# A change to a kernel

A Trainium2 kernel in raw Bass for eight cores. Each change is traced through the code before it is run; then its result is given, and at the end why.

## The inputs

From the reference program:

~~~python
D_MODEL = 1024
BATCH = 8
SEQ = 2048
DEPTH = 1
DEC_BATCH = 128
DEC_SEQ = 8
PAST_LEN = 16384
PAGE_SIZE = 128
D_MIX = D_MODEL
D_REC = D_MIX // 2
D_CONV = D_MIX - D_REC
H_REC = 4
DK = D_REC // H_REC
DV = D_REC // H_REC
CONV_W = 3
D_FF = 4 * D_MODEL
CHUNK = 64
N_MOD = 6
N_IN = 4 * D_REC + 3 * D_CONV
SPLITS = (D_REC, 2 * D_REC, 3 * D_REC, 4 * D_REC,
          4 * D_REC + D_CONV, 4 * D_REC + 2 * D_CONV)
EPS = 1e-6
kernel_name = "hymba_hgrn2_shortconv_adaln_step"
def setup_inputs(seed: int = 0) -> dict:
    key = jax.random.key(seed)
    ks = jax.random.split(key, 16)
    f32 = jnp.float32
    nrm = lambda k, shp, s: jax.random.normal(k, shp, f32) * s
    return {
        "x_prompt": nrm(ks[0], (BATCH, SEQ, D_MODEL), 1.0),
        "x_sample": nrm(ks[1], (DEC_BATCH, DEC_SEQ, D_MODEL), 1.0),
        "state_rec": nrm(ks[2], (DEPTH, DEC_BATCH, H_REC, DK, DV), 1.0),
        "state_conv": nrm(ks[3], (DEPTH, DEC_BATCH, CONV_W - 1, D_CONV), 1.0),
        "c_prompt": nrm(ks[4], (BATCH, D_MODEL), 1.0),
        "c_sample": nrm(ks[5], (DEC_BATCH, D_MODEL), 1.0),
        "lower_bounds": nrm(ks[6], (DEPTH + 1, D_REC), 0.1),
        "w_ada": nrm(ks[7], (DEPTH, D_MODEL, N_MOD * D_MODEL), 0.5 * D_MODEL ** -0.5),
        "b_ada": nrm(ks[8], (DEPTH, N_MOD * D_MODEL), 0.02),
        "w_in": nrm(ks[9], (DEPTH, D_MODEL, N_IN), D_MODEL ** -0.5),
        "w_conv": nrm(ks[10], (DEPTH, CONV_W, D_CONV), CONV_W ** -0.5),
        "g_onorm": 1.0 + nrm(ks[11], (DEPTH, D_REC), 0.02),
        "w_out": nrm(ks[12], (DEPTH, D_MIX, D_MODEL), D_MIX ** -0.5),
        "w_up": nrm(ks[13], (DEPTH, D_MODEL, D_FF), D_MODEL ** -0.5),
        "w_down": nrm(ks[14], (DEPTH, D_FF, D_MODEL), D_FF ** -0.5),
        "g_final": 1.0 + nrm(ks[15], (D_MODEL,), 0.02),
    }
~~~

## The kernel

This version passes the check below. Parts that the changes do not touch are left out, as marked.

~~~python
import heapq
import math
from contextlib import ExitStack
import numpy as np
import concourse.bass as bass
import concourse.mybir as mybir
from concourse.ap import AP
from concourse.bass_utils import run_bass_kernel_spmd
F32 = mybir.dt.float32
BF16 = mybir.dt.bfloat16
ALU = mybir.AluOpType
AF = mybir.ActivationFunctionType
EPS = 1e-6
NCORES = 8
CR8, NCF = 4, 20
CI, CM64, CM8, NCD, CO, CS64, CS8, NCB_ = 0, 128, 256, 384, 384, 512, 1024, 1536
ENGS = ["pe", "act", "dve", "pool", "sp"]
class Buf:
    __slots__ = ("name", "w", "r", "rng", "group", "ov", "dram", "sub", "old")
    def __init__(self, name, rng=None, group=None):
        self.name = name
        self.w = None
        self.r = []
        self.rng = rng
        self.group = group
        self.ov = None
        self.sub = {}
        self.old = []
    def renew(self):
        self.r, self.sub, self.old = [], {}, [o for o in self.all() if o is not None]
    def all(self):
        return self.old + [self.w] + self.r + [o for w, r in self.sub.values() for o in [w] + r]
# ... lines 33 to 35 left out
class Prog:
    DMA_BW = 330.0
    HW_SHARE = 0.15
    SWDGE_DEPTH = 6
    LAT = {"pe": 200.0, "act": 180.0, "dve": 180.0, "pool": 200.0, "sp": 60.0}
    OWN = 190.0
    PE_SLACK = 300.0
    DMA_SLACK = 4000.0
    POOL_SLACK = 3000.0
    BANKS = ["B%d" % i for i in range(8)]
    CAPS = {"G": (2, 4), "M": (1, 2), "N": (0, 1), "U": (2, 3), "O": (1, 2), "D": (0, 1), "P": (0, 2), "X": (0, 8), "Y": (0, 1)}
    FIFO = "PXUN"
    def __init__(self, nc):
        self.nc = nc
        self.ops = []
        self.bufs = {}
        self.chans = {}
        self.base = 0
        self.swdge = []
        self.tenants = []
        self.vb_of = {}
    def bank(self, cls):
        k = len(self.tenants)
        name = "%s~%d" % (cls, k)
        self.bufs[name] = Buf(name)
        self.tenants.append((cls, name))
        self.vb_of[name] = k
        return k, name
    def buf(self, name, rng=None, group=None):
        assert name not in self.bufs, name
        x = self.bufs[name] = Buf(name, rng, group)
        return x
    def b(self, name):
        x = self.bufs.get(name)
        if x is None:
            x = self.bufs[name] = Buf(name)
        return x
    def overlaps(self, x):
        if x.ov is None:
            x.ov = []
            if x.rng is not None:
                for y in self.bufs.values():
                    if y is not x and y.rng is not None and y.rng[0] < x.rng[1] and x.rng[0] < y.rng[1]:
                        if x.group is None or x.group != y.group:
                            x.ov.append(y)
        return x.ov
    def op(self, eng, fn, r=(), w=(), cost=100.0, dma=None, prio=None):
        o = Op()
        o.eng, o.fn, o.cost, o.dma = eng, fn, cost, dma
        o.idx = len(self.ops)
        o.prio = self.base + o.idx if prio is None else prio
        o.signal = False
        o.slack = 0.0
        reads = [(self.b(x.split("#")[0]), x.partition("#")[2]) for x in r]
        writes = [(self.b(x.split("#")[0]), x.partition("#")[2]) for x in w]
        preds = {}
        def add(d, raw):
            if d is None or d is o:
                return
            preds[d.idx] = preds.get(d.idx, False) or raw
        for x, s in reads:
            if s:
                add(x.sub[s][0] if s in x.sub and x.sub[s][0] is not None else x.w, True)
            else:
                add(x.w, True)
                for p, _ in x.sub.values():
                    add(p, True)
        for x, s in writes:
            if s:
                p, q = x.sub.get(s, (None, []))
                for d in x.old + [x.w, p] + x.r + q:
                    add(d, False)
            else:
                for d in x.all():
                    add(d, False)
            for y in self.overlaps(x):
                for d in y.all():
                    add(d, False)
        o.preds = [(self.ops[i], raw) for i, raw in preds.items()]
        o.vbs = sorted({self.vb_of[x.name] for x, _ in reads + writes if x.name in self.vb_of})
        o.wn = w[0] if w else "-"
        o.chan = None
        if dma is not None and eng == "pool":
            if len(self.swdge) >= self.SWDGE_DEPTH:
                o.preds.append((self.swdge[-self.SWDGE_DEPTH], True))
            self.swdge.append(o)
        if dma is not None:
            key = eng + ((":in:" + writes[0][0].name) if (writes and (writes[0][0].rng is not None or not reads)) else (":out:" + reads[0][0].name))
            o.chan = key
            self.chans.setdefault(key, 0)
            self.chans[key] += 1
            o.chn = self.chans[key]
        for x, s in writes:
            if s:
                x.sub[s] = (o, [])
            else:
                x.w, x.r, x.sub, x.old = o, [], {}, []
        for x, s in reads:
            if (x, s) not in writes and (x, "") not in writes:
                if s:
                    x.sub.setdefault(s, (None, []))[1].append(o)
                else:
                    x.r.append(o)
        self.ops.append(o)
        return o
    def schedule(self):
        ops = self.ops
        succ = [[] for _ in ops]
        for o in ops:
            o.nleft = len(o.preds)
            o.est = 0.0
            for d, raw in o.preds:
                succ[d.idx].append(o)
        ready = {e: [] for e in ENGS}
        late = {e: [] for e in ENGS}
        busy = {e: False for e in ENGS}
        order = {e: [] for e in ENGS}
        queue = {"pool": [], "sp": [], "act": []}
        ev = []
        left = [0] * len(self.tenants)
        members = [[] for _ in self.tenants]
        for o in ops:
            for v in o.vbs:
                left[v] += 1
# ... lines 160 to 162 left out
        count = {c: 0 for c in self.CAPS}
        turn = {c: [v for v in reversed(range(len(self.tenants))) if self.tenants[v][0] == c] for c in self.CAPS}
        last_in = {}
        follow = []
        def room(o):
            for v in o.vbs:
                if home[v] is None:
                    c = self.tenants[v][0]
                    if c in self.FIFO and v != turn[c][len(turn[c]) - 1]:
                        return False
                    spare = len(idle) - sum(max(0, min(lo - count[k], len(turn[k]))) for k, (lo, hi) in self.CAPS.items() if k != c)
                    if count[c] >= self.CAPS[c][1] or (spare <= 0 if count[c] >= self.CAPS[c][0] else not idle):
                        return False
            return True
        def settle(o):
            for v in o.vbs:
                if home[v] is None:
                    home[v] = idle.pop(0)
                    turn[self.tenants[v][0]].remove(v)
                    count[self.tenants[v][0]] += 1
                    for d in members[last_in[home[v]]] if home[v] in last_in else ():
                        follow.append((o.idx, d.idx))
                    last_in[home[v]] = v
        S = {"seq": 0, "tq": 0.0, "win": 0, "wbusy": 0.0, "cold": True}
        def push(t, kind, o):
            S["seq"] += 1
            heapq.heappush(ev, (t, S["seq"], kind, o))
        def rates():
            hw = [k for k in ("sp", "act") if queue[k]]
            if queue["pool"]:
                r = {k: self.HW_SHARE / len(hw) for k in hw}
                r["pool"] = 1.0 - (self.HW_SHARE if hw else 0.0)
                return r
            return {k: 1.0 / len(hw) for k in hw}
        def next_fluid():
            r = rates()
            return S["tq"] + min(queue[k][0][1] / v for k, v in r.items()) if r else None
        def advance(to):
            while S["tq"] < to - 1e-9:
                r = rates()
                if not r:
                    S["tq"] = to
                    return
# ... lines 206 to 214 left out
            def roll(to):
                while (S["win"] + 1) * 3413.0 <= to:
                    S["cold"] = S["wbusy"] < 0.5 * 3413.0
                    S["wbusy"] = 0.0
                    S["win"] += 1
# ... lines 220 to 312 left out
    def ordered(self, plan):
        for i, d in plan[2]:
            self.ops[i].preds.append((self.ops[d], False))
        return {e: [self.ops[i] for i in plan[1][e]] for e in ENGS}
    def emit(self, plan):
# ... lines 318 to 372 left out
        with ExitStack() as es:
            esem = {e: es.enter_context(nc.semaphore("sem_" + e)) for e in ["pe", "act", "dve", "pool"]}
            csem = {}
            for i, c in enumerate(self.chans):
                csem[c] = es.enter_context(nc.semaphore("ch%d" % i))
# ... lines 378 to 384 left out
            def run(e, h):
                for o in order[e]:
                    for key, (val, d) in need_of[o.idx].items():
                        if d.chan is not None:
                            h.wait_ge(csem[key], val * 16)
                        else:
                            h.wait_ge(esem[key], d.cnt)
                    ins = o.fn(h)
                    if o.chan is not None:
# ... lines 394 to 400 left out
            def _(t):
                run("pe", t)
            @block.scalar
            def _(t):
                run("act", t)
            @block.vector
            def _(t):
                run("dve", t)
            @block.gpsimd
            def _(t):
                run("pool", t)
            @block.sync
            def _(t):
                run("sp", t)
def nfree(ap):
    n = 1
    for d in ap.shape[1:]:
        n *= d
    return n
def build_program():
    return assemble(assemble(None))
def assemble(plan):
    nc = bass.Bass("TRN2", target_bir_lowering=False)
    def din(name, shape):
        return nc.dram_tensor(name, shape, F32, kind="ExternalInput").ap()
    def dout(name, shape):
        return nc.dram_tensor(name, shape, F32, kind="ExternalOutput").ap()
# ... lines 428 to 435 left out
    x1_d = nc.dram_tensor("x1", [17, 128, 1024], F32, kind="Internal").ap()
    gate_d = nc.dram_tensor("gates", [17, 2048], F32, kind="Internal").ap()
    kv_d = nc.dram_tensor("kvs", [2, 128, 512], BF16, kind="Internal").ap()
    P = Prog(nc)
    es = ExitStack()
    es.enter_context(nc.allow_non_contiguous_dma(reason="small one-time strided vector loads / state rows"))
    def mm(specs, r, w, prio=None):
        specs = list(specs)
        def fn(e):
            ins = None
            for (o_, l_, r_, st, sp_) in specs:
                ins = e.matmul(o_, lhsT=l_, rhs=r_, start=st, stop=sp_, skip_group_check=True)
            return ins
        c = sum(max(nfree(s[2]) * 0.4167 + 2.5, 25.0) for s in specs)
        return P.op("pe", fn, r, w, c, prio=prio)
    def tr(specs, r, w, prio=None):
        specs = list(specs)
        def fn(e):
            ins = None
            for (o_, i_, id_) in specs:
                ins = e.transpose(out=o_, in_=i_, identity=id_)
            return ins
        return P.op("pe", fn, r, w, 56.0 * len(specs), prio=prio)
# ... lines 459 to 471 left out
    def vec_cost(eng, ap, mode):
        n = nfree(ap)
        return (75.0 + n * 1.042 / mode) if eng == "dve" else (100.0 + n * 2.3)
    def tt(eng, out, in0, in1, op, r, w, prio=None, mode=1.0):
        return P.op(eng, lambda e: e.tensor_tensor(out=out, in0=in0, in1=in1, op=op), r, w, vec_cost(eng, out, mode), prio=prio)
    def ts(eng, out, in0, s1, s2, op0, op1, r, w, prio=None, mode=2.0):
        if op1 is None:
            f = lambda e: e.tensor_scalar(out=out, in0=in0, scalar1=s1, scalar2=None, op0=op0)
        else:
            f = lambda e: e.tensor_scalar(out=out, in0=in0, scalar1=s1, scalar2=s2, op0=op0, op1=op1)
        return P.op(eng, f, r, w, vec_cost(eng, out, mode), prio=prio)
    def stt(out, in0, scalar, in1, op0, op1, r, w, prio=None):
        return P.op("dve", lambda e: e.scalar_tensor_tensor(out=out, in0=in0, scalar=scalar, in1=in1, op0=op0, op1=op1),
                    r, w, vec_cost("dve", out, 1.0) + 45.0, prio=prio)
    def scan(out, d0, d1, r, w, prio=None):
        return P.op("dve", lambda e: e.tensor_tensor_scan(out=out, data0=d0, data1=d1, initial=0.0, op0=ALU.mult, op1=ALU.add),
                    r, w, vec_cost("dve", out, 0.5), prio=prio)
    def copy(eng, out, in_, r, w, prio=None):
        if eng == "act":
            return act(out, in_, AF.Copy, r, w, prio=prio)
        return P.op(eng, lambda e: e.tensor_copy(out=out, in_=in_), r, w, vec_cost(eng, out, 1.0), prio=prio)
    def memset(eng, ap, val, w):
        return P.op(eng, lambda e: e.memset(ap, val), [], w, 200.0)
    def turn(out, in_, r, w, nbytes):
        return P.op("sp", lambda e: e.dma_start_transpose(out=out, in_=in_), r, w, 600.0, dma=2.0 * nbytes)
    def dma(eng, out, in_, r, w, nbytes, prio=None, after=()):
        c = {"pool": 1000.0, "sp": 600.0, "act": 100.0}[eng]
        o = P.op(eng, lambda e: e.dma_start(out=out, in_=in_), r, w, c, dma=float(nbytes), prio=prio)
        o.preds += [(d, True) for d in after]
        return o
    at = {"p": 0}
    top = {"m": 0}
    def place(name, shape, dt=F32, offset=None):
        n = 1
        for d in shape[1:]:
            n *= d
        size = n * (4 if dt == F32 else 2)
        size = (size + 31) // 32 * 32
        if offset is None:
            offset = at["p"]
            at["p"] += size
        t = nc.alloc_sbuf_tensor_at(name, shape, dt, offset=SB0 + offset)
        return t, (offset, offset + size)
    def one(name, shape, dt=F32, offset=None):
        t, rg = place(name, shape, dt, offset)
        P.buf(name, rg)
        return t
    SB0 = (nc.sbuf_base + 63) // 64 * 64
    SBN = nc.sbuf_usable_end - SB0
    class Ring:
        def __init__(self, name, n, shape, dt=F32, offset=None):
            self.t, self.names, self.i = [], [], 0
            for k in range(n):
                t, rg = place("%s%d" % (name, k), shape, dt, offset)
                if offset is not None:
                    offset = rg[1]
                P.buf("%s%d" % (name, k), rg)
                self.t.append(t)
                self.names.append("%s%d" % (name, k))
            self.end = rg[1]
        def take(self):
            k = self.i % len(self.t)
            self.i += 1
            P.bufs[self.names[k]].renew()
            return self.t[k], self.names[k]
# ... lines 537 to 554 left out
    def mix_slot(i, offset=None):
        t, rg = place("mix%d" % i, [128, 8, 256], BF16, offset)
        for j in range(8):
            P.buf("mix%d_%d" % (i, j), (rg[0] + j * 512, rg[0] + (j + 1) * 512))
        mix.append(t)
# ... lines 560 to 581 left out
    WX = Ring("WX", 4, [128, 512], F32, offset=u0 + 16384)
# ... lines 583 to 599 left out
    WR = Ring("W", 9, [128, 512])
    class View(Ring):
        def __init__(self, items):
            self.t, self.names, self.i = [x[0] for x in items], [x[1] for x in items], 0
    wall = list(zip(WR.t, WR.names)) + list(zip(WX.t, WX.names))
    NBR = View(wall[0:2]); WT = View(wall[2:5]); WF = View(wall[5:9]); ER = View(wall[9:13])
    h2T, _ = place("h2T", [128, 8, 384], BF16, offset=w0 + 6 * 2048)
# ... lines 607 to 612 left out
    SR = Ring("S", 2, [128, 512], F32, offset=xG + 4096)
# ... lines 614 to 627 left out
    modT = one("modT", [128, 32, 17])
    kmS = one("kmS", [128, 512], BF16, offset=md0)
    cF = one("cF", [128, NCF]); selb = one("selb", [128, 2], BF16); cb0 = at["p"]
    cB = one("cB", [128, NCB_], BF16)
# ... lines 632 to 635 left out
    ident = cB[:, CI:CI + 128]; onesb = cB[:, CO:CO + 128]
    badaT = vecT[:, 0:48]; lbT = vecT[:, 48:56].rearrange("p (r h) -> p r h", h=4)
    wcT = vecT[:, 56:68].rearrange("p (j c) -> p j c", c=4); gon = vecT[:, 68:72]
    PSB = {n_: nc.alloc_psum_tensor(n_, [128, 512], F32) for n_ in Prog.BANKS}
    class Banks:
        def __init__(self, cls):
            self.cls = cls
        def take(self):
            k, n = P.bank(self.cls)
            return PSB[plan[0][k] if plan else "B0"], n
    GA, MR, NR, UR, OR, DR, PR, GB, YB = (Banks(c) for c in "GMNUODPXY")
# ... lines 647 to 649 left out
    def load_ada(j):
        t, n = (ada0R if j < 4 else adaR).take()
        ada_slot[j] = (t, n)
        dma("pool", flat(t), wada_d[j], [], [n], MB2)
    def load_in(j):
        dma("pool", flat(win[j]), win_d[j], [], [win_n[j]], MB2)
    def load_states():
        for q in range(2):
            dma("pool", flat(St[q]), srec_d[:, q * 4096:(q + 1) * 4096], [], [St_n[q]], MB2)
    def load_out(j):
        dma("pool", flat(wout[j]), wout_d[j], [], [wout_n[j]], MB2)
    def load_up(j):
        dma("pool", flat(wup[j]), wup_d[j], [], [wup_n[j]], MB2)
    def load_dn(j, after=()):
        dma("pool", flat(wdn[j]), wdn_d[j], [], [wdn_n[j]], MB2, after=after)
    P.buf("cBm", P.bufs["cB"].rng, "cB")
    dma("sp", cin[:].rearrange("p k n -> p (k n)"), cc_d[:, :], [], ["cin"], 128 * 544)
    dma("pool", cB[:, 0:NCD], cB_d[:, :], [], ["cB"], 128 * 4 * NCD)
    dma("sp", cF[:], cF_d[:, :], [], ["cF"], 128 * 4 * NCF)
    dma("sp", vecT[:], vec_d[:, :], [], ["vecT"], 128 * 288)
    memset("pool", cB[:, CO:CO + 128], 1.0, ["cBm"])
    for c0, n in ((CS64, 64), (CS8, 8)):
        memset("pool", cB[:, c0:c0 + 512], 1.0, ["cBm"])
        memset("pool", cB[:, c0:c0 + 512].rearrange("p (c t) -> p c t", t=n)[:, :, 0:1], 0.0, ["cBm"])
    act(ctmp[:], cin[:], AF.Exp, ["cin"], ["ctmp"], scale=-1.0)
    act(ctmp[:], ctmp[:], AF.Ln, ["ctmp"], ["ctmp"], bias=1.0)
# ... lines 676 to 681 left out
    act(lbv[:], oml[:], AF.Exp, ["oml"], ["lbv"], scale=-1.0)
    ts("dve", oml[:], lbv[:], -1.0, 1.0, ALU.mult, ALU.add, ["lbv"], ["oml"])
    ts("dve", gon, gon, math.sqrt(128.0), None, ALU.mult, None, ["vecT"], ["vecT"])
    def mod_block(bi, first, j0, out_j0):
        bank, bn = DR.take()
        t, n = ada_slot[bi]
        half = 0 if first else 1
        for cj in range(4):
            col = cj * 17
            mm([(bank[:, col:col + 17], t[:, k, cj * 128:(cj + 1) * 128], scT[:, k, :], k == 0, k == 7) for k in range(8)],
               [n, "scT"], [bn])
        name = "modT%d#%d" % (out_j0 // 8, half)
        out_j0, j0 = out_j0 + 4 * half, j0 + 4 * half
        m = modT[:, out_j0:out_j0 + 4, :]
        tt("dve", m, bank[:, 0:68].rearrange("p (a b) -> p a b", b=17),
           badaT[:, j0:j0 + 4].unsqueeze(2).to_broadcast([128, 4, 17]), ALU.add, [bn, "vecT"], [name])
        if out_j0 // 8 in (1, 3):
            ts("dve", m, m, 1.0, None, ALU.add, None, [name], [name])
    def gate_half(bi, g, half, gt, gt_n):
        t, n = ada_slot[bi]
        bank, bn = DR.take()
        mm([(bank[0:17, :], scT[:, k, :], t[:, k, :], k == 0, k == 7) for k in range(8)], [n, "scT"], [bn])
        c0 = half * 512
        tt("dve", gt[0:17, c0:c0 + 512], bank[0:17, :], gt[0:17, c0:c0 + 512], ALU.add, [bn, "%s#%d" % (gt_n, half)], ["%s#%d" % (gt_n, half)])
    def gates(g, after=()):
        gt, gt_n = xrR.take()
        src = bg_d[g * 1024:(g + 1) * 1024]
        dma("sp", gt[0:17, :], src.partition_broadcast(17), [], [gt_n], 17 * 4096, after=after)
        for half in range(2):
            gate_half((4 if g == 0 else 10) + half, g, half, gt, gt_n)
        dma("sp", gate_d[:, g * 1024:(g + 1) * 1024], gt[0:17, :], [gt_n], ["gated%d" % g], 17 * 4096)
    def gates_wide(sample):
# ... lines 714 to 719 left out
        for half in range(2):
# ... lines 721 to 723 left out
            for k in range(8):
                lhs = ex[:, k, :] if sample else scT[:, k, 0:1].to_broadcast([128, 128])
                specs.append((bank[:, :], lhs, t[:, k, :], k == 0, False))
            specs.append((bank[:, :], selb[0:4, half:half + 1].to_broadcast([4, 128]), bgr[0:4, :], False, True))
            mm(specs, [n, "scT", "selb", "bgr"] + ([exn] if sample else []), [bn])
            copy("act", G[:, half * 512:(half + 1) * 512], bank[:, :], [bn], ["%s#%d" % (gn, half)])
    def bias_rows():
        (b_, bn), (c_, cn) = WT.take(), WT.take()
        dma("sp", b_[0:4, :], bg4_d[:, :], [], [bn], 4 * 2048)
        copy("dve", selb[0:4, :], cF[0:4, 2:4], ["cF"], ["selb"])
        copy("dve", bgr[0:4, :], b_[0:4, :], [bn], ["bgr"])
        tt("dve", c_[0:4, :], b_[0:4, :], bgr[0:4, :], ALU.subtract, [bn, "bgr"], [cn])
        ts("dve", b_[0:4, :], bgr[0:4, :], cF[0:4, 0:1], None, ALU.mult, None, ["bgr", "cF", cn], [bn])
        stt(bgr[0:4, :], c_[0:4, :], cF[0:4, 1:2], b_[0:4, :], ALU.mult, ALU.add, [cn, bn, "cF"], ["bgr"])
    def load_gates(g, sample=True, prompt=True):
        gd = gate_d[:, g * 1024:(g + 1) * 1024]
        if prompt:
            dma("sp", Gp[:], gd[0:1, :].to_broadcast([128, 1024]), ["gated%d" % g], ["Gp"], 128 * 4096)
        if sample:
            dma("sp", Gs[:], AP(gate_d.tensor, 2048 + g * 1024, [[2048, 16], [0, 8], [1, 1024]]), ["gated%d" % g], ["Gs"], 128 * 4096)
    def rstd(src, src_n, junk, junk_n):
        s_, sn = stR.take()
        act(junk, src, AF.Square, [src_n], [junk_n, sn], accum=s_[:])
        act(s_[:], s_[:], AF.Ln, [sn], [sn], scale=1.0 / 1024, bias=EPS)
        act(s_[:], s_[:], AF.Exp, [sn], [sn], scale=-0.5)
        return s_, sn
    def fetch(src_d, rdeps, ring=None, eng="act"):
        x, xn = (ring or xnR).take()
        dma(eng, x[:], src_d, rdeps, [xn], 128 * 4096)
        return x, xn
    def normed(src_d, rdeps, buf=None):
        x, xn = buf or fetch(src_d, rdeps)
        nb, nbn = NBR.take()
        nbv = nb[:].bitcast(BF16)
        s_, sn = rstd(x[:], xn, nbv, nbn)
        ts("dve", nbv, x[:], s_[:], None, ALU.mult, None, [xn, sn], [nbn])
        return nbv, nbn
    def sample_mod(nbv, nbn, dst, dst_n, c0, j_sh, j_sc, spare=None):
        M, Mn = NR.take()
        Mb = M[:, :].bitcast(BF16)
        tr([(Mb[:, j * 128:(j + 1) * 128], nbv[:, j * 128:(j + 1) * 128], ident) for j in range(8)], [nbn, "cB"], [Mn])
        for jh in range(2):
            W, Wn = (spare[0][:, jh * 512:(jh + 1) * 512], "%s#%d" % (spare[1], jh)) if spare else WT.take()
            trv = Mb[:, jh * 512:(jh + 1) * 512].rearrange("p (j s t) -> p j s t", s=16, t=8)
            tmv = W[:].rearrange("p (j s t) -> p j s t", s=16, t=8)
            hv = dst[:, jh * 4:(jh + 1) * 4, c0:c0 + 128].rearrange("p j (s t) -> p j s t", t=8)
            scb = AP(modT, (j_sc + 4 * jh) * 17 + 1, [[544, 128], [17, 4], [1, 16], [0, 8]])
            shb = AP(modT, (j_sh + 4 * jh) * 17 + 1, [[544, 128], [17, 4], [1, 16], [0, 8]])
            tt("dve", tmv, trv, scb, ALU.mult, [Mn, "modT%d#%d" % (j_sc // 8, jh)], [Wn])
            tt("dve", hv, tmv, shb, ALU.add, [Wn, "modT%d#%d" % (j_sh // 8, jh)], ["%s#%d" % (dst_n, jh)])
    def norm1(kind, ti, eng="act"):
        hi = (0, 2, 1)[hcnt[0]] if hcnt[0] < 3 else (hcnt[0] + 1) % 2
        h, hn = hT[hi], "hT%d" % hi
        hcnt[0] += 1
        if kind == "s":
            x = fetch(xs_d[:, :], [])
            nbv, nbn = normed(None, None, x)
            sample_mod(nbv, nbn, h, hn, 0, 0, 8, x)
            return h, hn
        nbs = [normed(None, None, fetch(xp_d[(ti * 2 + b) * 128:(ti * 2 + b + 1) * 128, :], [], None, eng)) for b in range(2)]
        for jh in range(2):
            M, Mn = NR.take()
            Mb = M[:, :].bitcast(BF16)
            for b in range(2):
                tr([(Mb[:, j * 256 + b * 128:j * 256 + (b + 1) * 128], nbs[b][0][:, (jh * 4 + j) * 128:(jh * 4 + j + 1) * 128], ident)
                    for j in range(4)], [nbs[b][1], "cB"], [Mn])
            for j in range(4):
                jj = jh * 4 + j
                ts("dve", h[:, jj, :], Mb[:, j * 256:(j + 1) * 256], modT[:, 8 + jj, 0:1], modT[:, jj, 0:1], ALU.mult, ALU.add,
                   [Mn, "modT0#%d" % jh, "modT1#%d" % jh], ["%s#%d" % (hn, jj)], mode=1.0)
        return h, hn
    hcnt = [0]
    xs_first = {}
    def norm_first(ti):
        hi = (0, 2, 1)[ti]
        hcnt[0] += 1
        nbs = [normed(None, None, x) for x in xs_first[ti]]
        for jh in range(2):
            M, Mn = NR.take()
            Mb = M[:, :].bitcast(BF16)
            for b in range(2):
                tr([(Mb[:, j * 256 + b * 128:j * 256 + (b + 1) * 128], nbs[b][0][:, (jh * 4 + j) * 128:(jh * 4 + j + 1) * 128], ident)
                    for j in range(4)], [nbs[b][1], "cB"], [Mn])
            copy("act" if jh else "dve", nT[ti][:, jh * 4:(jh + 1) * 4, :], Mb[:, :].rearrange("p (j t) -> p j t", t=256), [Mn], ["nT%d#%d" % (ti, jh)])
        return hT[hi], "hT%d" % hi
    def load_first(ti):
        xs_first[ti] = [fetch(xp_d[(ti * 2 + b) * 128:(ti * 2 + b + 1) * 128, :], [], xeR if ti == 1 else None, "pool") for b in range(2)]
    def mod_first(ti, shift):
        h, hn = hs[ti]
        for jj in range(8):
            if shift:
                ts("dve", h[:, jj, :], nT[ti][:, jj, :], modT[:, 8 + jj, 0:1], modT[:, jj, 0:1], ALU.mult, ALU.add,
                   ["nT%d#%d" % (ti, jj // 4), "modT0#%d" % (jj // 4), "modT1#%d" % (jj // 4)], ["%s#%d" % (hn, jj)])
            else:
                ts("dve", h[:, jj, :], nT[ti][:, jj, :], modT[:, 8 + jj, 0:1], None, ALU.mult, None, ["nT%d#%d" % (ti, jj // 4), "modT1#%d" % (jj // 4)], ["%s#%d" % (hn, jj)])
    def shift_first():
        v = modT[:, 0:8, 0:1]
        copy("dve", shl[:, :, 0:1], v, ["modT0"], ["shl"])
        tt("dve", shl[:, :, 1:2], v, shl[:, :, 0:1], ALU.subtract, ["modT0", "shl"], ["shl"])
        bank, bn = DR.take()
        for hd in range(4):
            mm([(bank[:, hd * 2:hd * 2 + 2], win[1][:, k, hd * 128:(hd + 1) * 128], shl[:, k, :], k == 0, k == 7) for k in range(8)],
               [win_n[1], "shl"], [bn])
        copy("dve", cfe[:], bank[:, 0:8], [bn], ["cfe"])
        c3 = cfe[:].rearrange("p (h a) -> p h a", a=2)
        tt("dve", c3[:, :, 0:1], c3[:, :, 0:1], c3[:, :, 1:2], ALU.add, ["cfe"], ["cfe"])
        act(ecf[:], c3[:, :, 0:1].rearrange("p h a -> p (h a)"), AF.Exp, ["cfe"], ["ecf"], scale=-1.0)
    state = {"T": None, "dec": None, "uc": None, "mixi": 0}
    def proj(h, hn, blk, heads, TT):
        bank, bn = GA.take()
        for i, hd in enumerate(heads):
            mm([(bank[:, i * TT:(i + 1) * TT], win[blk][:, k, hd * 128:(hd + 1) * 128], h[:, k, 0:TT], k == 0, k == 7) for k in range(8)],
               [win_n[blk], hn], [bn])
        return bank, bn
    def mixer_tile(kind, ti, last, h, hn, xblk, mark=()):
        TT = 256 if kind == "p" else 128
        NB = TT // 128
        C = 64 if kind == "p" else 8
        NCH = TT // C
        NCB = 128 // C
        NH = 512 // TT
        groups = [list(range(i, i + NH)) for i in range(0, 4, NH)]
        smask = cB[:, CS64:CS64 + 512] if kind == "p" else cB[:, CS8:CS8 + 512]
        nmask = cB[:, CM64:CM64 + 128] if kind == "p" else cB[:, CM8:CM8 + 128]
        dec, dec_n = (decR if kind == "p" else decS).take()
        qd, nk, Eg = {}, {}, {}
        third = kind == "p" and ti == 2
        first = kind == "p" and ti < 2
        As = []
        for g, heads in enumerate(groups):
            bank, bn = proj(h, hn, 1, heads, TT)
            A_, an = (A2R if third else WF).take()
            act(A_[:], bank[:, :], AF.Exp, [bn], [an], scale=-1.0)
# ... lines 857 to 862 left out
        for g, heads in enumerate(groups):
            A_, an = As[g]
            L_, ln_ = (E2R if third else ER).take(); C_, cn = (WT if first or third else WF).take()
            if first:
                for i, hd in enumerate(heads):
                    ts("dve", A_[:, i * TT:(i + 1) * TT], A_[:, i * TT:(i + 1) * TT], ecf[:, hd:hd + 1], None, ALU.mult, None, ["%s#%d" % (an, i), "ecf"], ["%s#%d" % (an, i)])
                act(A_[:], A_[:], AF.Ln, [an], [an], bias=1.0)
            act(A_[:], A_[:], AF.Exp, [an], [an], scale=-1.0)
# ... lines 871 to 892 left out
        for g, heads in enumerate(groups):
# ... lines 894 to 896 left out
            qd[g] = (q_, qn)
        def hv(d, hd, a, b):
            g, i = hd // NH, hd % NH
            return d[g][0][:, i * TT + a:i * TT + b]
        def dn(d):
            return [d[g][1] for g in range(len(groups))]
# ... lines 903 to 937 left out
            def inter(ci, sb, sbn):
                mm([(O[:, hd * 128 + ci * C:hd * 128 + (ci + 1) * C], sb[:, hd * 128:(hd + 1) * 128],
                     hv(qd, hd, t0 + ci * C, t0 + (ci + 1) * C), False, ci == NCB - 1) for hd in range(4)], [sbn] + dn(qd), [On])
            def bdec(dt_, c):
                return dt_[:, :, c:c + 1].to_broadcast([128, 4, 128])
# ... lines 943 to 983 left out
        for g, ccs in enumerate(groups):
            bC, nC = proj(h, hn, 5, ccs, TT)
            cs, csn = ER.take()
            copy("act", cs[:], bC[:, :], [nC], [csn])
            css.append((cs, csn))
        yield "C"
        for g, ccs in enumerate(groups):
            cs, csn = css[g]
            bH, nH = proj(h, hn, 6, ccs, TT)
            ub, ubn = ubR.take()
            y, yn = WF.take()
            ys.append((y, yn))
            if kind == "p":
# ... lines 997 to 1004 left out
                for i, cc in enumerate(ccs):
                    yi = y[:, i * 256:(i + 1) * 256]
                    act(yi, uv[:, i, 0:256], AF.Copy, [ubn, "vecT"], ["%s#%d" % (yn, i)], scale=wcT[:, 0, cc:cc + 1])
                    for j in (1, 2):
                        stt(yi, uv[:, i, j:j + 256], wcT[:, j, cc:cc + 1], yi, ALU.mult, ALU.add, [ubn, "vecT", "%s#%d" % (yn, i)], ["%s#%d" % (yn, i)])
            else:
                for i, cc in enumerate(ccs):
                    if i > 0 and i % 2 == 0:
                        ub, ubn = ubR.take()
                    uf = ub[:].rearrange("p a b -> p (a b)")
# ... lines 1015 to 1021 left out
                    for j in (1, 2):
                        stt(yv, uv[:, :, j:j + 8], wcT[:, j, cc:cc + 1], yv, ALU.mult, ALU.add,
                            ["%s#c%d" % (ubn, i % 2), "%s#u%d" % (ubn, i % 2), "vecT", "%s#%d" % (yn, i)], ["%s#%d" % (yn, i)])
        if kind == "p":
            state["uc"] = (uc, ucn)
        yield "H"
        for g, ccs in enumerate(groups):
            y, yn = ys[g]
            bB, nB = proj(h, hn, 4, ccs, TT)
            tt("dve", mx[:, 4 + ccs[0]:4 + ccs[0] + NH, 0:TT], bB[:, :].rearrange("p (c t) -> p c t", t=TT),
               y[:].rearrange("p (c t) -> p c t", t=TT), ALU.mult, [nB, yn], [mxn[4 + cc] for cc in ccs])
        yield "B"
        if last or kind == "s":
            if kind == "p":
                dma("sp", convp_d[:, :, :], uc[:, :, :], [ucn], ["convop"], 4096)
            else:
                dma("sp", convs_d[:, :, :], uco[:], ["uco"], ["convos"], 65536)
        if last:
            Tp, tpn, dp, dpn, cp = state["T"]
            y, yn = SbF
            tt("pool", y[:].rearrange("p (h v) -> p h v", v=128), Tp[:].rearrange("p (h v) -> p h v", v=128),
               dp[:, :, cp:cp + 1].to_broadcast([128, 4, 128]), ALU.mult, [tpn, dpn], [yn])
            dma("sp", recp_d[:, :], y[:], [yn], ["recp"], 262144)
        G, gn = (Gp, "Gp") if kind == "p" else (Gs, "Gs")
        for b in range(NB):
            xr, xrn = xrR.take()
            src = xp_d[(ti * 2 + b) * 128:(ti * 2 + b + 1) * 128, :] if kind == "p" else xs_d[:, :]
            dma("sp", xr[:], src, [], [xrn], 128 * 4096, after=mark)
            for dh in range(2):
                bank, bn = PR.take()
                mm([(bank[:, :], mx[:, j, b * 128:(b + 1) * 128], wout[dh][:, j, :], j == 0, j == 7) for j in range(8)], mxn + [wout_n[dh], "%s#%d" % (gn, dh)], [bn])
                W, Wn = WT.take()
                sl = slice(dh * 512, (dh + 1) * 512)
                tt("dve", W[:], bank[:, :], G[:, sl], ALU.mult, [bn, "%s#%d" % (gn, dh)], [Wn])
                tt("dve" if last else "pool", xr[:, sl], xr[:, sl], W[:], ALU.add, ["%s#%d" % (xrn, dh), Wn], ["%s#%d" % (xrn, dh)])
            dma("sp", x1_d[xblk + b], xr[:], [xrn], ["x1_%d" % (xblk + b)], 128 * 4096)
    def fetch2(blk):
        return fetch(x1_d[blk], ["x1_%d" % blk], None, "sp")
    def norm2(blocks, h2T, pre, s0=0, got=(), cross=False):
        for i, blk in enumerate(blocks):
            s = s0 + i
            x = got[i] if i < len(got) else fetch2(blk)
            if pre == "h2T0_":
                P.bufs[x[1]].w.slack = 14000.0
            nbv, nbn = normed(None, None, x)
            dst = h2T0[:, s, :, :] if pre == "h2T0_" else h2T[:, :, s * 128:(s + 1) * 128]
            if blk == SAMPLE:
                sample_mod(nbv, nbn, dst, pre + "%d" % s, 0, 16, 24, x)
                continue
            if cross:
                hn = pre + "%d" % s
                turn(dst, nbv, [nbn], [hn], 128 * 2048)
                for j in range(8):
                    ts("dve", dst[:, j, :], dst[:, j, :], modT[:, 24 + j, 0:1], modT[:, 16 + j, 0:1], ALU.mult, ALU.add,
                       ["%s#%d" % (hn, j), "modT2#%d" % (j // 4), "modT3#%d" % (j // 4)], ["%s#%d" % (hn, j)])
                continue
            M, Mn = NR.take()
            Mb = M[:, :].bitcast(BF16)
            tr([(Mb[:, j * 128:(j + 1) * 128], nbv[:, j * 128:(j + 1) * 128], ident) for j in range(8)], [nbn, "cB"], [Mn, pre + "%d" % s])
            for j in range(8):
                ts("dve", dst[:, j, :], Mb[:, j * 128:(j + 1) * 128], modT[:, 24 + j, 0:1], modT[:, 16 + j, 0:1],
                   ALU.mult, ALU.add, [Mn, "modT2#%d" % (j // 4), "modT3#%d" % (j // 4)], [pre + "%d#%d" % (s, j)], mode=1.0)
    def up(blocks, h2T, pre, f0=0, f1=32):
        N = 128 * len(blocks)
        for fc in range(f0, f1):
            bank, bn = GB.take()
            if pre == "h2T0_":
                o3, rhs = bank[:, 0:N].rearrange("p (s t) -> p s t", t=128), lambda k: h2T0[:, :, k, :]
            else:
                o3, rhs = bank[:, 0:N], lambda k: h2T[:, k, 0:N]
            mm([(o3, wup[fc // 4][:, k, (fc % 4) * 128:(fc % 4 + 1) * 128], rhs(k), k == 0, k == 7) for k in range(8)],
               [wup_n[fc // 4]] + [pre + "%d" % s for s in range(len(blocks))], [bn])
            if pre == "h2T0_":
                act(bank[:, 0:N], bank[:, 0:N], AF.Relu, [bn], [bn])
                act(uT[:, fc, 0:N], bank[:, 0:N], AF.Square, [bn], ["uT%d" % fc])
                continue
            W, Wn = WB.take()
            act(W[:, 0:N], bank[:, 0:N], AF.Relu, [bn], [Wn])
            tt("dve", uT[:, fc, 0:N], W[:, 0:N], bank[:, 0:N], ALU.mult, [Wn, bn], ["uT%d" % fc])
            if states and fc % 8 == 4:
                state_step(states.pop(0))
    def state_step(ci):
        v3 = lambda t: t[:].rearrange("p (h v) -> p h v", v=128)
        S, Sn = SR.take()
        dma("sp", S[:], srec_d[:, ci * 512:(ci + 1) * 512], [], [Sn], 262144)
        ts("dve", kmS[:], kS[:], cF[:, CR8 + ci:CR8 + ci + 1], None, ALU.mult, None, ["kS", "cF"], ["kmS", "modT0", "modT1"], mode=1.0)
        U, Un = YB.take()
        mm([(U[:, hd * 128:(hd + 1) * 128], kmS[:, hd * 128:(hd + 1) * 128], vS[:, hd * 128:(hd + 1) * 128], True, True)
            for hd in range(4)], ["kmS", "vS"], [Un])
        tt("dve", S[:], S[:], U[:, :], ALU.subtract, [Sn, Un], [Sn])
        tt("pool", v3(S), v3(S), decS.t[0][:, :, ci:ci + 1].to_broadcast([128, 4, 128]), ALU.mult, [Sn, "decs0"], [Sn])
        dma("sp", recs_d[ci], S[:], [Sn], ["recs%d" % ci], 262144)
    def down(blocks, first):
# ... lines 1115 to 1119 left out
        def part(s, dh, a):
            bank, bn = banks[(s, dh)]
            mm([(bank[:, :], uT[:, a * 8 + k, s * 128:(s + 1) * 128], wdn[dh * 4 + a][:, k, :], a == 0 and k == 0, a == 3 and k == 7)
                for k in range(8)], ["uT%d" % (a * 8 + k) for k in range(8)] + [wdn_n[dh * 4 + a]], [bn])
        def evac(s, dh):
            bank, bn = banks[(s, dh)]
            G, gn = (Gs, "Gs") if blocks[s] == SAMPLE else (Gp, "Gp")
            W, Wn = WB.take()
            sl = slice(dh * 512, (dh + 1) * 512)
            x, xn = xr[s]
            tt("dve", W[:], bank[:, :], G[:, sl], ALU.mult, [bn, gn], [Wn])
            tt("pool", x[:, sl], x[:, sl], W[:], ALU.add, ["%s#%d" % (xn, dh), Wn], ["%s#%d" % (xn, dh)])
        def final(s):
            x, xn = xr[s]
            W, Wn = WB.take()
            s_, sn = rstd(x[:], xn, W[:].bitcast(BF16), Wn)
            stt(x[:], x[:], s_[:], gfin_b[:], ALU.mult, ALU.mult, [xn, sn, "gfin_b"], [xn])
            blk = blocks[s]
            dst = ys_d[:, :] if blk == SAMPLE else yp_d[blk * 128:(blk + 1) * 128, :]
            dma("sp", dst, x[:], [xn], ["y%d" % blk], 128 * 4096)
        def finish(s):
            x, xn = xr[s]
            sums = []
            pieces = [(0, 512, "pool"), (512, 768, "dve"), (768, 1024, "dve")]
            for c0, c1, eng in pieces:
                bank, bn = GB.take()
                dh, h0 = c0 // 512, c0 % 512
                for a in range(4):
                    mm([(bank[:, 0:c1 - c0], uT[:, a * 8 + k, s * 128:(s + 1) * 128], wdn[dh * 4 + a][:, k, h0:h0 + c1 - c0],
                         a == 0 and k == 0, a == 3 and k == 7) for k in range(8)],
                       ["uT%d" % (a * 8 + k) for k in range(8)] + [wdn_n[dh * 4 + a]], [bn])
                W, Wn = WB.take()
                tt("dve", W[:, 0:c1 - c0], bank[:, 0:c1 - c0], Gp[:, c0:c1], ALU.mult, [bn, "Gp"], [Wn])
                tt(eng, x[:, c0:c1], x[:, c0:c1], W[:, 0:c1 - c0], ALU.add, [xn + "#%d" % c0, Wn], [xn + "#%d" % c0])
                s_, sn = stR.take()
                act(W[:].bitcast(BF16)[:, 0:c1 - c0], x[:, c0:c1], AF.Square, [xn + "#%d" % c0], [Wn, sn], accum=s_[:])
                sums.append((s_, sn))
                if c1 < 1024:
                    tt("pool", x[:, c0:c1], x[:, c0:c1], gfin_b[:, c0:c1], ALU.mult, [xn + "#%d" % c0, "gfin_b"], [xn + "#%d" % c0])
            (a_, an), (b_, bn), (s_, sn) = sums
            tt("dve", a_[:], a_[:], b_[:], ALU.add, [an, bn], [an])
            ts("dve", a_[:], a_[:], 1.0 / 1024, EPS, ALU.mult, ALU.add, [an], [an])
            act(s_[:], s_[:], AF.Ln, [sn, an], [sn], scale=1.0 / 1024, bias=a_[:])
            act(s_[:], s_[:], AF.Exp, [sn], [sn], scale=-0.5)
# ... lines 1164 to 1166 left out
            stt(y[:, 768:1024], x[:, 768:1024], s_[:], gfin_b[:, 768:1024], ALU.mult, ALU.mult, [xn + "#768", sn, "gfin_b"], [yn + "#1"])
            ts("dve", y[:, 512:768], x[:, 512:768], s_[:], None, ALU.mult, None, [xn + "#512", sn], [yn + "#0"])
            z, zn = xnR.take()
            act(z[:, 0:512], x[:, 0:512], AF.Copy, [xn + "#0", sn], [zn], scale=s_[:])
# ... lines 1171 to 1194 left out
    def keep():
        dma("sp", kS[:], kv_d[0], ["kvd0"], ["kS"], 131072)
        dma("sp", vS[:], kv_d[1], ["kvd1"], ["vS"], 131072)
        states.extend(range(16))
    SAMPLE = 16
    states = []
    tiles = [("p", 0), ("p", 1), ("p", 2), ("p", 3), ("s", 0), ("p", 4), ("p", 5), ("p", 6), ("p", 7)]
    hs = {}
    bgroups = [[0, 1, SAMPLE], [2, 3, 4], [5, 6, 7], [8, 9, 10], [11, 12, 13], [14, 15]]
    late = []
    def gen(n_):
        kind, ti = tiles[n_]
        return mixer_tile(kind, ti, kind == "p" and ti == 7, hs[n_][0], hs[n_][1], SAMPLE if kind == "s" else ti * 2, late if n_ < 3 else ())
    load_first(0)
    load_ada(2); load_ada(3)
# ... lines 1210 to 1213 left out
    for n_ in range(2):
        hs[n_] = norm_first(n_)
    mod_block(2, True, 8, 8)
    mod_block(3, False, 8, 8)
    gs = [gen(0), gen(1)]
    def steps(ns, names):
        for step in names:
            for n_ in ns:
                assert next(gs[n_]) == step
    for n_ in range(2):
        mod_first(n_, False)
    steps((0, 1), "A")
    mod_block(0, True, 0, 0)
    mod_block(1, False, 0, 0)
    shift_first()
    for n_ in range(2):
        mod_first(n_, True)
    steps((0, 1), "FV")
    hs[2] = norm1(*tiles[2], eng="pool")
# ... lines 1233 to 1247 left out
    steps((2,), "CHB")
    gates_wide(True)
    dma("sp", ucar[:].rearrange("p c t -> p (c t)"), scv_d[:, :], [], ["ucar"], 128 * 512, after=late)
    load_ada(6); load_ada(7)
    def late_mod(q):
        for i in range(2):
            mod_block(6 + 2 * q + i, i == 0, 24 + 8 * q, 16 + 8 * q)
    late_mod(0)
    load_ada(8); load_ada(9)
    for g_ in gs:
        for _ in g_:
            pass
    def walk():
        for n_ in range(3, 7):
            hs[n_ + 1] = norm1(*tiles[n_ + 1])
            for step in gen(n_):
                yield n_, step
            yield n_, None
        hs[8] = norm1(*tiles[8])
        g7, g8 = gen(7), gen(8)
        for n_, g, k in ((7, g7, 4), (8, g8, 4), (7, g7, 9), (8, g8, 9)):
            for _ in range(k):
                step = next(g, None)
                yield n_, step
                if step is None:
                    break
    for n_, step in walk():
            if n_ == 5 and step is None:
                load_up(0); load_up(1)
            if n_ == 3 and step == "F":
                late_mod(1)
                load_ada(10); load_ada(11)
            if n_ == 3 and step == "G":
                gates(1)
                load_states()
            if step == "B" and n_ in (5, 6, 7):
                norm2(bgroups[0][n_ - 5:n_ - 4], None, "h2T0_", n_ - 5)
            if step == "R" and n_ + 1 == len(tiles):
                got = [fetch2(blk) for blk in bgroups[1][:2]]
            if step == "B" and n_ + 1 == len(tiles):
                for j in range(2, 8):
                    load_up(j)
                load_dn(0)
                load_dn(1)
    mixed = [[o for o in P.ops if o.eng == "pe"][-1]]
    for j in range(2, 8):
        load_dn(j, mixed)
    WB = WT = View(wall[2:6])
    load_gates(1, sample=False)
    for n_, bl in enumerate(bgroups):
        if n_ == 0:
            up(bl, None, "h2T0_", 0, 12)
            norm2(bgroups[1], h2T, "h2T", 0, got)
            up(bl, None, "h2T0_", 12, 32)
            load_gates(1, prompt=False)
            dma("sp", gfin_b[:], gfin_d.partition_broadcast(128), [], ["gfin_b"], 128 * 4096)
        else:
            if n_ == 1:
                keep()
            up(bl, h2T, "h2T")
        if 0 < n_ < len(bgroups) - 1:
            norm2(bgroups[n_ + 1], h2T, "h2T", cross=True)
        down(bl, n_ == 0)
    if plan is None:
        es.close()
        return P.schedule()
    P.emit(plan)
    es.close()
    return nc
def _consts():
    cf = np.zeros((128, NCF), np.float32)
    p = np.arange(128)
    s_, t_ = p[:, None], p[None, :]
    cf[:4, 0] = (1, 0, 1, 0)
    cf[:4, 1] = (0, 1, 0, 1)
    cf[:4, 2] = (1, 1, 0, 0)
    cf[:4, 3] = (0, 0, 1, 1)
    for c in range(16):
        cf[:, CR8 + c] = (p // 8 == c)
    cb = np.zeros((128, NCD), np.float32)
    cb[:, CI:CI + 128] = np.eye(128, dtype=np.float32)
    cb[:, CM64:CM64 + 128] = -((s_ // 64 == t_ // 64) & (t_ >= s_)).astype(np.float32)
    cb[:, CM8:CM8 + 128] = -((s_ // 8 == t_ // 8) & (t_ >= s_)).astype(np.float32)
    return cf, cb
_CACHE = {}
def kernel(x_prompt, x_sample, state_rec, state_conv, c_prompt, c_sample, lower_bounds, w_ada, b_ada,
           w_in, w_conv, g_onorm, w_out, w_up, w_down, g_final):
    f = lambda a: np.ascontiguousarray(np.asarray(a, dtype=np.float32))
    x_prompt, x_sample, state_rec, state_conv = f(x_prompt), f(x_sample), f(state_rec), f(state_conv)
    c_prompt, c_sample = f(c_prompt), f(c_sample)
    if "nc" not in _CACHE:
        _CACHE["nc"] = build_program()
    nc = _CACHE["nc"]
# ... lines 1341 to 1359 left out
    R = res.results
# ... lines 1361 to 1369 left out
~~~

## The check

Each version is built for the chip and then run in the instruction-level simulator with its race detector on. The run must end, and the outputs must be finite and agree with the reference within bounds. A version can fail by a data race, a semaphore race, a deadlock, NaN or inf, wrong values, a read of memory that it has not written, or a refusal by the build. The simulator fills memory that was never written with NaN and refuses most reads of bytes that still belong to an earlier tile.

## Change 1, to the kernel above

~~~diff
--- before.py
+++ after.py
@@ -759,18 +759,15 @@
         ts("dve", nbv, x[:], s_[:], None, ALU.mult, None, [xn, sn], [nbn])
         return nbv, nbn
     def sample_mod(nbv, nbn, dst, dst_n, c0, j_sh, j_sc, spare=None):
-        M, Mn = NR.take()
-        Mb = M[:, :].bitcast(BF16)
-        tr([(Mb[:, j * 128:(j + 1) * 128], nbv[:, j * 128:(j + 1) * 128], ident) for j in range(8)], [nbn, "cB"], [Mn])
+        turn(dst[:, :, c0:c0 + 128], nbv, [nbn], [dst_n + "#d0"], 128 * 2048)
         for jh in range(2):
             W, Wn = (spare[0][:, jh * 512:(jh + 1) * 512], "%s#%d" % (spare[1], jh)) if spare else WT.take()
-            trv = Mb[:, jh * 512:(jh + 1) * 512].rearrange("p (j s t) -> p j s t", s=16, t=8)
             tmv = W[:].rearrange("p (j s t) -> p j s t", s=16, t=8)
             hv = dst[:, jh * 4:(jh + 1) * 4, c0:c0 + 128].rearrange("p j (s t) -> p j s t", t=8)
             scb = AP(modT, (j_sc + 4 * jh) * 17 + 1, [[544, 128], [17, 4], [1, 16], [0, 8]])
             shb = AP(modT, (j_sh + 4 * jh) * 17 + 1, [[544, 128], [17, 4], [1, 16], [0, 8]])
-            tt("dve", tmv, trv, scb, ALU.mult, [Mn, "modT%d#%d" % (j_sc // 8, jh)], [Wn])
-            tt("dve", hv, tmv, shb, ALU.add, [Wn, "modT%d#%d" % (j_sh // 8, jh)], ["%s#%d" % (dst_n, jh)])
+            tt("dve", tmv, hv, scb, ALU.mult, [dst_n + "#d0", "modT%d#%d" % (j_sc // 8, jh)], [Wn])
+            tt("dve", hv, tmv, shb, ALU.add, [Wn, dst_n + "#d0", "modT%d#%d" % (j_sh // 8, jh)], ["%s#%d" % (dst_n, jh)])
     def norm1(kind, ti, eng="act"):
         hi = (0, 2, 1)[hcnt[0]] if hcnt[0] < 3 else (hcnt[0] + 1) % 2
         h, hn = hT[hi], "hT%d" % hi
@@ -781,6 +778,13 @@
             sample_mod(nbv, nbn, h, hn, 0, 0, 8, x)
             return h, hn
         nbs = [normed(None, None, fetch(xp_d[(ti * 2 + b) * 128:(ti * 2 + b + 1) * 128, :], [], None, eng)) for b in range(2)]
+        if ti >= 4:
+            for b in range(2):
+                turn(h[:, :, b * 128:(b + 1) * 128], nbs[b][0], [nbs[b][1]], ["%s#d%d" % (hn, b)], 128 * 2048)
+            for jj in range(8):
+                ts("dve", h[:, jj, :], h[:, jj, :], modT[:, 8 + jj, 0:1], modT[:, jj, 0:1], ALU.mult, ALU.add,
+                   [hn + "#d0", hn + "#d1", "modT0#%d" % (jj // 4), "modT1#%d" % (jj // 4)], ["%s#%d" % (hn, jj)])
+            return h, hn
         for jh in range(2):
             M, Mn = NR.take()
             Mb = M[:, :].bitcast(BF16)
@@ -1070,10 +1074,10 @@
                 continue
             if cross:
                 hn = pre + "%d" % s
-                turn(dst, nbv, [nbn], [hn], 128 * 2048)
+                turn(dst, nbv, [nbn], [hn + "#d0"], 128 * 2048)
                 for j in range(8):
                     ts("dve", dst[:, j, :], dst[:, j, :], modT[:, 24 + j, 0:1], modT[:, 16 + j, 0:1], ALU.mult, ALU.add,
-                       ["%s#%d" % (hn, j), "modT2#%d" % (j // 4), "modT3#%d" % (j // 4)], ["%s#%d" % (hn, j)])
+                       [hn + "#d0", "modT2#%d" % (j // 4), "modT3#%d" % (j // 4)], ["%s#%d" % (hn, j)])
                 continue
             M, Mn = NR.take()
             Mb = M[:, :].bitcast(BF16)
@@ -1281,7 +1285,7 @@
                 gates(1)
                 load_states()
             if step == "B" and n_ in (5, 6, 7):
-                norm2(bgroups[0][n_ - 5:n_ - 4], None, "h2T0_", n_ - 5)
+                norm2(bgroups[0][n_ - 5:n_ - 4], None, "h2T0_", n_ - 5, cross=True)
             if step == "R" and n_ + 1 == len(tiles):
                 got = [fetch2(blk) for blk in bgroups[1][:2]]
             if step == "B" and n_ + 1 == len(tiles):
@@ -1297,7 +1301,7 @@
     for n_, bl in enumerate(bgroups):
         if n_ == 0:
             up(bl, None, "h2T0_", 0, 12)
-            norm2(bgroups[1], h2T, "h2T", 0, got)
+            norm2(bgroups[1], h2T, "h2T", 0, got, cross=True)
             up(bl, None, "h2T0_", 12, 32)
             load_gates(1, prompt=False)
             dma("sp", gfin_b[:], gfin_d.partition_broadcast(128), [], ["gfin_b"], 128 * 4096)
~~~

### Trace

1. The hunks in order.
   - `sample_mod`: the PE transpose into an N-class PSUM bank is dropped. A `turn` on sp writes `dst[:, :, c0:c0+128]` under `dst_n#d0`; two DVE multiplies read `hv` in place of PSUM.
   - `norm1`: for `ti >= 4`, two turns write halves of `h` under `#d0` and `#d1`; eight in-place `ts` follow.
   - `norm2` cross path: the turn's write name goes from `hn` to `hn#d0`, and the reads follow.
   - The `h2T0_` calls and the `bgroups[1]` call now pass `cross=True`.

2. Tiles and slots. `hcnt` gives p0 hT0, p1 hT2, p2 hT1. Then `(hcnt+1)%2` gives p3 hT0, s hT1, p4 hT0, p5 hT1, p6 hT0, p7 hT1. The transposing DMA therefore writes hT1 for s (d0), hT0 for p4 (d0, d1), hT1 for p5, hT0 for p6 and hT1 for p7. p2 and p3 keep the PSUM path.

3. Does a `ts` on `h[:, jj, :]` read before both halves land? Its reads are `hn#d0` and `hn#d1`. In `op`, `add(x.sub[s][0] if s in x.sub ... else x.w, True)` finds both turns, because they were created just before. All 256 columns are covered: 0:128 by b=0 and 128:256 by b=1. RAW is present for all eight jj.

4. Does a turn overwrite `h` while an earlier tile still reads it? A sub write adds `x.old + [x.w, p] + x.r + q`. `proj` reads `hn` whole, so each PE reader goes into `x.r`. No whole write to `hT` appears in the printed lines to clear that list. p6's d0 turn therefore depends on every proj of p3 and p4. p3's `#jj` writers are not direct predecessors of p4's d0 turn, but proj reads them through `for p, _ in x.sub.values()`, so they are ordered transitively. The same holds for hT1: p2, then s, then p5. WAR closes.

5. Does proj see the `ts` results? A whole read adds `x.w` and every sub writer: d0, d1 and #0 to #7. For the s tile the latest writers are d0, #0 and #1; #2 to #7 are stale p2 writers and harmless. The two s writes, `jh*4:(jh+1)*4`, cover chunks 0 to 7. Each reads `dst_n#d0` and its own W half, so the in-place `hv` write follows its own multiply through Wn.

6. Channels and semaphores. For sp the key is `sp:in:hT0` if the buffer has a range (its allocation is left out). d0 and d1 of p4 then share one semaphore, counts 1 and 2. d1's predecessors hold no d0, so both can be in flight together. The Trainium skill's DMA page says that two DMAs in flight on one semaphore can meet an intermediate wait with mixed increments.

7. Which waits could be intermediate? Every `ts` needs both turns, and `need_of` holds one value per key, so the natural wait is 32 for p4. That value is met only when both have landed. proj also names both. On hT1: s is count 1, p5 counts 2 and 3, p7 counts 4 and 5, so p5's `ts` waits for 48. Issuing d1 before d0 does not alter the full count.

8. One remaining single predecessor: p6's d0 turn has p4's d0 as `p`, count 1, value 16. Could that wait be met while p4's d1 is in flight? The same turn also depends on p4's proj readers and `ts` readers, each of which follows 32. Whether the 16 is emitted or dropped as implied is decided in left-out lines of `emit`. If it is emitted, sp reaches it well after the pair, normally with p4's dependent x1 stores issued between. Memory safety does not rest on it. A detector could object to that wait alone; this stays the main risk.

9. The `norm2` rename. Before, the turn wrote `hn` whole and cleared the lists; now it is d0. `up` reads `pre + "%d"` whole, which enters `x.r`, and the next group's d0 turn has `x.r` among its predecessors. For bgroups[2] onward, block s waits for the previous group's 32 matmul groups. The `ts` reads `#d0`, so it waits for the turn itself. Each h2T slot has one turn per group on its channel, ordered through the readers. WAR and RAW close.

10. First writes into `h2T` (bgroups[1]) and `h2T0`. h2T lies at `w0 + 6*2048` and takes 8*384*2 = 6144 bytes, the place of W6 to W8. The PE `tr` that `cross=True` now bypasses named `pre + "%d"` as a write, which carried the overlap waits. The new turn is itself the first writer, and `for y in self.overlaps(x): for d in y.all()` runs for sub writes too, given a range. The overlap waits move with it.

11. Source lifetime. `nbv` is the bf16 view of a [128,512] F32 slot, so [128,1024]. The turn reads `nbn`, which goes into its reader list; `renew` keeps old readers in `old`, and the next `normed` write depends on them. A DMA reader is waited on through its channel.

12. Operands. `turn` takes [128,1024] bf16 in SBUF into [128,8,128] bf16. The passing cross path already wrote that shape with a row step of 384; now the steps are 256 (hT) and 128 (h2T0). Start offsets of 0 or 256 bytes keep the 32-byte alignment. The multiply's `hv` has the 4-dim shape already used as output, and the skill's Vector page puts no bar on SBUF bf16 with an fp32 second input. Both inputs start at partition 0.

13. Transposing streams. The Trainium skill warns that transposes on two descriptor streams corrupt each other. All printed turns go through `e.dma_start_transpose` on sp, so one stream remains. Loads on act and pool are plain DMAs.

14. Removed PSUM users. N tenants shrink in number; FIFO order is built from the tenant list, so no stale entry waits. Both assemblies run the same code, so bank indices match. sp order comes from one list schedule over these predecessors, so no cycle forms.

15. `modT` reads. `modT0#`, `modT1#`, `modT2#` and `modT3#` are used as before. `state_step`'s whole writes of `modT0` and `modT1` take sub readers through `all()`, so the new `ts` readers are covered. bf16 values are moved exactly, so numerics match the PSUM route.

16. Weighing. No access lacks an edge. The riskiest new access is the d0/d1 pair on one channel; the reads `[hn + "#d0", hn + "#d1", ...]` close it by forcing the full count. The leftover single-half predecessor of the next tile, at 16 on hT0 or 32 on hT1, is the one place a semaphore race could be reported. The forecast is a pass, with that as the runner-up.

Verdict before the run: it passes the check (chance of passing: 69 in 100).

### Result

The version failed with a semaphore race.

~~~text
SemaphoreRace: Activation (I-6898) waits for semaphore $140 ch36 >= 16, which can be met by SP (I-10216) (incremented it to 16) and also by SP (I-10217) (incremented it to 32): on hardware the wait may pass after either.
~~~

## Trying a fix

The message has an Activation wait for 16 on ch36 and two SP increments, I-10216 to 16 and I-10217 to 32. The likely pair is p4's turns into hT0: the `key` line uses only the buffer name, so `#d0` and `#d1` share one channel. The turn of half 0 reads `nbs[0][1]`. When `NBR` gives that slot out again, the `Square` in `rstd` writes it and needs only this reader, count 1. Nothing orders half 1's increment after that wait or after half 0's. Step 11 passed this wait, and step 8 looked only at SP. `norm1`'s two turns set it off; p5, p6 and p7 have the same slip. The halves need separate counts. Splitting the key covers every such wait, step 8's too, and leaves the turns free to overlap.

~~~diff
--- before.py
+++ after.py
@@ -121,5 +121,5 @@
             self.swdge.append(o)
         if dma is not None:
-            key = eng + ((":in:" + writes[0][0].name) if (writes and (writes[0][0].rng is not None or not reads)) else (":out:" + reads[0][0].name))
+            key = eng + ((":in:" + writes[0][0].name + ("#d1" if writes[0][1] == "d1" else "")) if (writes and (writes[0][0].rng is not None or not reads)) else (":out:" + reads[0][0].name))
             o.chan = key
             self.chans.setdefault(key, 0)
~~~

Each half of `hT0` and `hT1` then has its own channel with one turn per tile. The next turn on a channel follows the proj readers of the previous one, so its increment comes after the counted one and no wait is ambiguous. The patch adds two semaphores; the total is not printed but probably fits. What weighs against a pass is a fault hidden behind the first one, in the `h2T0_` blocks or in left-out overlaps. Chance of passing: 80 in 100.

The patched version passed the check.

The pass confirms that the two halves' shared semaphore was the fault. The counts 16 and 32 fit p4's turns on `hT0`; on `hT1` counts 1 and 2 belong to the s turn and p5's half 0, which the patch leaves on one channel. That the waiting Activation is `Square` is read from the printed dependencies, since how `emit` picks its waits is left out. The patched version was not run on a chip. The patch cures the fault: each half has its own count, no order is added between the turns, and all of the change stays. It gives up two more semaphores.

## Why change 1 failed

In the passing kernel PE `tr` read these `NBR` slots, so ACT waited on PE's semaphore. The old cross turns wrote differently named h2T buffers, hence separate channels.

The rule comes from the message and from the Trainium skill's DMA page: early engine increments of a second DMA in flight can fill the first's count. A wait that counts only the first is therefore unsafe on a shared semaphore when the second's increment is ordered neither after the wait nor after the first's increment; a wait for the full count of both is safe. A chip could be harmed: `Square` could overwrite `nbv` while the turn still reads it.

The trace in hindsight. Step 11 is where it stopped short: "A DMA reader is waited on through its channel." That sentence is true, and the step named the next `normed` write, but it never worked out the value of its wait, which rests on a single turn.

Step 7 listed only the `ts` and proj waits, and asked for intermediate values only at the destination `h`. Following the turn's source as well, `nbs[b][0]`, through the two slots of `wall[0:2]` into `AF.Square` with `[junk_n, sn]`, gives the wait in printed code.

Step 6 had the hazard right. Step 8 looked for single-half waits, but called p6's d0 turn the "one remaining" one, which is false. Step 16 repeats the error: the reads `[hn + "#d0", hn + "#d1", ...]` force the full count only for `ts`, not for the reuse of each source slot.

To carry over. When two DMAs come to share a channel semaphore, list every later waiter on each one, including writers that reuse its source buffer, and check whether any needs only the first while the second may be in flight.
